# A change to a kernel

A Trainium2 kernel in Tile. Each change is traced through the code before it is run; then its result is given, and at the end why.

## The inputs

From the reference program:

~~~python
D_MODEL = 1024
BATCH = 1
SEQ = 256
DEPTH = 2
SSM_WIDTH = 512
SSM_GROUP = 16
SSM_GROUPS = SSM_WIDTH // SSM_GROUP
SSM_STATE = 64
LOG_DT_MIN = math.log(1e-3)
LOG_DT_MAX = math.log(1e-1)
ATTN_HEADS = 8
HEAD_DIM = 64
ATTN_WIDTH = ATTN_HEADS * HEAD_DIM
Q_BLOCK = 128
D_FF = 2816
FFN_RES = 0.5
N_SUB = 3
RMS_EPS = 1e-6
IN_WIDTH = SSM_WIDTH + 3 * ATTN_WIDTH + ATTN_HEADS + 2 * D_MODEL
kernel_name = "hybrid_s5_fox_macaron_adaln"
_drawn_inputs = setup_inputs
def setup_inputs(seed: int = 0) -> dict:
    key = jax.random.key(seed)
    ks = jax.random.split(key, 24)
    f32 = jnp.float32
    nrm = lambda k, shape, s: jax.random.normal(k, shape, f32) * s
    D, G, P, N = D_MODEL, SSM_GROUPS, SSM_STATE, SSM_GROUP
    a_im_init = jnp.pi * jnp.arange(P, dtype=f32)
    return {
        "x": nrm(ks[0], (BATCH, SEQ, D), 1.0),
        "c": nrm(ks[1], (BATCH, D), 1.0),
        "mod_w": nrm(ks[2], (DEPTH, D, N_SUB * 3 * D), 0.5 * D ** -0.5),
        "mod_b": nrm(ks[3], (DEPTH, N_SUB * 3 * D), 0.01),
        "norm_pre": 1.0 + nrm(ks[4], (DEPTH, N_SUB, D), 0.02),
        "norm_post": 1.0 + nrm(ks[5], (DEPTH, N_SUB, D), 0.02),
        "ffn_w_in": nrm(ks[6], (DEPTH, 2, D, 2 * D_FF), D ** -0.5),
        "ffn_w_out": nrm(ks[7], (DEPTH, 2, D_FF, D), D_FF ** -0.5),
        "mix_w_in": nrm(ks[8], (DEPTH, D, IN_WIDTH), D ** -0.5),
        "forget_b": 3.0 + nrm(ks[9], (DEPTH, ATTN_HEADS), 0.5),
        "ssm_a_re": -0.5 + nrm(ks[10], (DEPTH, G, P), 0.01),
        "ssm_a_im": a_im_init + nrm(ks[11], (DEPTH, G, P), 0.01),
        "ssm_log_dt": jax.random.uniform(ks[12], (DEPTH, G), f32, LOG_DT_MIN, LOG_DT_MAX),
        "ssm_b_re": nrm(ks[13], (DEPTH, G, P, N), (2 * N) ** -0.5),
        "ssm_b_im": nrm(ks[14], (DEPTH, G, P, N), (2 * N) ** -0.5),
        "ssm_c_re": nrm(ks[15], (DEPTH, G, N, P), (2 * P) ** -0.5),
        "ssm_c_im": nrm(ks[16], (DEPTH, G, N, P), (2 * P) ** -0.5),
        "ssm_d": nrm(ks[17], (DEPTH, SSM_WIDTH), 1.0),
        "glu_w": nrm(ks[18], (DEPTH, SSM_WIDTH, 2 * D), SSM_WIDTH ** -0.5),
        "attn_w_out": nrm(ks[19], (DEPTH, ATTN_WIDTH, D), ATTN_WIDTH ** -0.5),
        "mix_w_out": nrm(ks[20], (DEPTH, D, D), D ** -0.5),
    }
def setup_inputs(seed=0):
    import zlib
    import numpy as np
    out = dict(_drawn_inputs(seed))
    spreads = {}
    factors = {'mod_b': 2.841,
     'norm_pre': 4.477,
     'norm_post': 5.63,
     'ssm_a_re': 64.0,
     'ssm_a_im': 27.776,
     'ssm_log_dt': 30.368,
     'ssm_b_re': 38.92,
     'ssm_b_im': 39.496,
     'ssm_c_re': 37.52,
     'ssm_c_im': 38.72}
    for name, (base, spread) in spreads.items():
        noise = np.random.default_rng([zlib.crc32(name.encode()), seed]).standard_normal(out[name].shape)
        drawn = base * np.exp(spread * noise) if base else spread * noise
        out[name] = __import__('jax').numpy.asarray(drawn.astype(out[name].dtype))
    for name, factor in factors.items():
        out[name] = (out[name] * factor).astype(out[name].dtype)
    return out
~~~

## The kernel

This version passes the check below. Parts that the changes do not touch are left out, as marked.

~~~python
import inspect
import numpy as np
import concourse.bacc as bacc
import concourse.bass as bass
import concourse.tile as tile
from concourse import bass_utils, mybir
F32 = mybir.dt.float32
F32R = mybir.dt.float32r
I32 = mybir.dt.int32
AF = mybir.ActivationFunctionType
ALU = mybir.AluOpType
AX = mybir.AxisListType
P = 128
D = 1024
SEQ = 256
NL = 2
FF = 2816
NU = FF // 256
TAIL = 4
H = 8
DH = 64
EPS = 1e-6
ROOT = 32.0
NEG = -1e30
MAGIC = 12582912.0
RAW = 11
SLOTS = 42
AHEAD = 6
HELD = 4
DEEP = 10
SPREAD = ((0, -4), (14, -10), (4, -12))
HOLD = 0.6
KEPT = {"ffn": 10, "mix0": 7, "mix1": 24, "mix2": 23, "mix3": 14, "mix4": 11}
TABLES = (11, 8)
TICKS = (1, 2)
FIRST = 1
TURN = 0.8
FRESH = 1.0
SLACK = 0.3
HASTE = 0.9
NEAR = 1
LATER = 4
SCAN, GELU, MERGE, TR = 0.5, 0.95, 0.5, 1.5
ENG = {mybir.EngineType.PE, mybir.EngineType.DVE, mybir.EngineType.Activation, mybir.EngineType.SP, mybir.EngineType.Pool}
CHUNK = {"u": 0, "q": 512, "k": 1024, "v": 1536, "ga0": 2056, "ga1": 2568, "gb0": 3080, "gb1": 3592}
def sub_weights(l, s, first=False):
    if s != 1:
        f = s // 2
        fi = lambda i: [("fi", l, f, i, j) for j in range(4)]
        fo = lambda i: [("fo", l, f, 2 * i), ("fo", l, f, 2 * i + 1)]
        if first:
            out = []
            for i in range(4, NU):
# ... lines 54 to 64 left out
    for c in ("v", "ga0", "q", "k", "u", "ga1", "gb0", "gb1"):
        out += [("mi", l, c, j) for j in range(4)]
    out += [("ao", l, k) for k in range(4)]
    for n in range(2):
        out += [("gl", l, n, k) for k in range(4)]
    out += [("mo", l, k) for k in range(8)]
    return out
def vec(l, s, r):
    return [("mod", l, s, r, b) for b in range(8)]
def stream_order():
    order = []
    first = [("mod", 0, 0, r, k) for k in range(8) for r in (1, 0)]
    order += first[0:2] + [("fi", 0, 0, 0, 0)] + first[2:4]
    for n in range(1, 16):
        order += [("fi", 0, 0, n % 4, n // 4)] + first[3 + n:4 + n]
    mods = [
        vec(0, 0, 2) + vec(0, 1, 1) + vec(0, 1, 0),
        vec(0, 2, 1) + vec(0, 2, 0) + vec(0, 1, 2),
# ... lines 83 to 86 left out
    ]
    mods[2] += vec(1, 2, 1) + vec(1, 2, 0)
    for g in range(6):
        l, s = divmod(g, 3)
        w = sub_weights(l, s, g == 0)
        m = mods[g]
        lo, hi = SPREAD[0 if g == 0 else 1 + s % 2]
        hi += len(w)
        at = [lo + (hi - lo) * i // len(m) for i in range(len(m))]
        n = 0
        for i, key in enumerate(w):
            while n < len(m) and at[n] <= i:
                order.append(m[n])
                n += 1
            order.append(key)
        assert n == len(m)
    return order
class Timed:
    def __init__(self, plan, name, eng):
        self.plan, self.name, self.eng = plan, name, eng
    def __getattr__(self, op):
        f = getattr(self.eng, op)
        def call(*a, **k):
            r = f(*a, **k)
            outs = [k.get("out", a[0] if a else None), k.get("accum_out")]
            aps = [x for x in (*a, *k.values()) if isinstance(x, bass.AP)]
            self.plan.issue(self.name, op, [x for x in outs if isinstance(x, bass.AP)], aps, a)
            return r
        return call
class Task:
    def __init__(self, plan, gen, rank):
        self.plan, self.gen, self.rank, self.done = plan, gen, rank, False
        plan.tasks.append(self)
        self.at = 0.0
        plan.run(self)
    def request(self):
        return self.eng, self.at
    def run(self):
        self.eng = None
        try:
            self.eng, *deps = next(self.gen)
            if self.eng == "wait":
                self.on = deps[0]
            else:
                self.at = self.plan.ready(deps)
        except StopIteration:
            self.done, self.eng = True, None
            self.at = max(self.plan.clk[e] for e in ("dve", "act")) + self.plan.LATENCY
            self.plan.tasks.remove(self)
class Plan:
    LATENCY = 0.2
    DRAIN = 0.12
    SETS = {AF.Silu: 0, AF.Exp: 1, AF.Gelu_apprx_tanh: 2}
    def __init__(self):
        self.clk = dict.fromkeys(("pe", "dve", "act", "pool", "dma"), 0.0)
        self.times, self.tasks, self.untimed = {}, [], set()
        self.busy = False
        self.floor, self.set, self.last = None, 0, set()
    def ready(self, deps, eng=None):
        at = lambda t, e: 0.0 if e == eng else t
        return max((d if isinstance(d, float) else at(*self.times.get(d.tensor.name, (0.0, eng))) for d in deps),
                   default=0.0)
# ... lines 149 to 181 left out
    def run(self, task):
        busy, self.busy = self.busy, True
        task.run()
        self.busy = busy
# ... lines 186 to 203 left out
    def pace(self):
        while not self.busy:
            t = self.pick(self.clk["pe"])
            if t is None:
                return
            self.run(t)
    def advance(self, cond):
        while not cond():
            t = self.pick(1e9)
            assert t is not None
            self.run(t)
    def finish(self, task):
        while not task.done:
            if task.eng == "pe":
                self.clk["pe"] = max(self.clk["pe"], task.at)
                self.run(task)
            elif task.eng == "wait":
                self.finish(task.on)
                self.run(task)
            else:
                self.advance(lambda: task.done or task.eng in ("pe", "wait"))
    def tick(self, most=9):
        for t in list(self.tasks):
            eng, at = t.request()
            if eng == "pe" and at <= self.clk["pe"] + 0.2 and most:
                self.run(t)
                most -= 1
class Part:
    def __init__(self, plan, request, run, rank):
        self.request, self.run, self.get_rank = request, run, rank
        plan.tasks.append(self)
    rank = property(lambda self: self.get_rank())
class Later:
    def __init__(self, plan, vector):
        self.plan, self.vector, self.ops = plan, vector, []
    def __getattr__(self, op):
        return lambda *a, **k: self.ops.append((getattr(self.vector, op), a, k))
    def run(self):
        end = 0.0
        while self.ops:
            if self.plan.clk["dve"] >= end:
                yield "dve",
                end = self.plan.clk["dve"] + TURN
            f, a, k = self.ops.pop(0)
            f(*a, **k)
            f = a = k = None
    def mix(self, a, b):
        na, nb = len(a), len(b)
        i = j = 0
        while i < na or j < nb:
            if j == nb or i < na and i * nb <= j * na:
                self.ops.append(a[i])
                i += 1
            else:
                self.ops.append(b[j])
                j += 1
    def take(self):
        ops, self.ops = self.ops, []
        return ops
class Stream:
    def __init__(self, kb, ws, order):
        self.kb, self.ws, self.order, self.plan = kb, ws, order, kb.plan
        self.dma = 0
        self.kept = KEPT["ffn"]
        self.hurry, self.over = None, []
        self.raw, self.mods, self.split = [], [], []
        self.live, self.fresh = {}, set()
        ahead = lambda: 0.4 if len(self.fresh) < NEAR else 1 if len(self.fresh) < AHEAD else 4
        Part(self.plan, self.hi_at, self.hi, ahead)
        Part(self.plan, self.lo_at, self.lo, ahead)
        Part(self.plan, self.mod_at, self.mod, self.mod_rank)
    def pump(self, most=None):
        kb, most = self.kb, most or RAW
        while self.dma < len(self.order) and len(self.raw) + len(self.mods) < most and self.used() < self.room():
            key = self.order[self.dma]
            t = kb.r4(f"raw{self.dma}")
            self.plan.floor = self.over[-DEEP] if len(self.over) >= DEEP else 0.0
            kb.nc.sync.dma_start(t, self.ws[self.dma])
            self.plan.floor = None
            (self.mods if key[0] == "mod" else self.raw).append((key, t))
            self.dma += 1
    def used(self):
        return len(self.raw) + len(self.mods) + 2 * (len(self.live) + len(self.split))
    def room(self):
        return SLOTS - self.kept - (TABLES[self.kb.stage] if self.kb.stage is not None else 0)
    def hi_at(self):
        if not self.raw or self.used() >= self.room() and len(self.fresh) + len(self.split) > 1:
            return None, 0.0
        return "act", self.plan.ready([self.raw[0][1]])
    def hi(self, early=False):
        key, t = self.raw.pop(0)
        hi = self.kb.r4("hi", F32R)
        if early:
            self.kb.nc.vector.tensor_copy(hi, t)
        else:
            self.kb.nc.scalar.activation(hi, t, AF.Copy)
        self.split.append((key, t, hi))
        self.pump()
    def lo_at(self):
        return ("dve", self.plan.ready([self.split[0][2]])) if self.split else (None, 0.0)
    def lo(self):
        key, t, hi = self.split.pop(0)
        lo = self.kb.r4("lo", F32R)
        self.kb.nc.vector.tensor_tensor(lo, t, hi, op=ALU.subtract)
        self.live[key] = hi, lo
        self.fresh.add(key)
        self.over.append(self.plan.clk["dve"])
    def mod_at(self):
        return ("dve", self.plan.ready([self.mods[0][1]])) if self.mods else (None, 0.0)
    def mod_rank(self):
        if self.mods and self.mods[0][0][1:3] == (0, 0) and self.mods[0][0][4] < FIRST:
            return 0
        return self.hurry if self.hurry is not None else 1 if len(self.mods) >= HELD else 3
    def mod(self):
        self.kb.mod_piece(*self.mods.pop(0))
        self.over.append(self.plan.clk["dve"])
        self.pump()
    def need(self, key):
        if key not in self.live:
            self.plan.advance(lambda: key in self.live)
        self.fresh.discard(key)
        return self.live[key]
    def done(self, key):
        del self.live[key]
        self.pump()
class Engines:
    def __init__(self, plan, nc):
        self.tensor = Timed(plan, "pe", nc.tensor)
        self.vector = Timed(plan, "dve", nc.vector)
        self.scalar = Timed(plan, "act", nc.scalar)
        self.gpsimd = Timed(plan, "pool", nc.gpsimd)
        self.sync = Timed(plan, "dma", nc.sync)
        self.raw = nc
class Kern:
    def __init__(self, tc, I, out, order):
        self.plan = Plan()
        self.tc, self.nc, self.I, self.out = tc, Engines(self.plan, tc.nc), I, out
        self.rows, self.vecs, self.xr, self.stage, self.bt = {}, {0, 1}, {}, None, None
        self.order = order
        self.n = 0
    def r4(self, name, dtype=F32, shape=(P, D)):
        self.n += 1
        return self.r4p.tile(list(shape), dtype, tag="r4", name=f"{name}_{self.n}")
    def sm(self, name, w=16):
        self.n += 1
        return self.smp.tile([P, 16], F32, tag="sm", name=f"{name}_{self.n}")[:, 0:w]
    def psum(self, name):
        self.n += 1
        return self.psp.tile([P, D], F32, tag="ps", name=f"{name}_{self.n}")
    def task(self, gen, rank=0):
        return Task(self.plan, gen, rank)
    def finish(self, task):
        self.plan.finish(task)
    def tick(self, most=9):
        self.plan.tick(most)
    def mm3(self, out, lh, ll, rh, rl, first, last):
        mm = self.nc.tensor.matmul
        mm(out, lh, rh, start=first, stop=False)
        mm(out, lh, rl, start=False, stop=False)
        mm(out, ll, rh, start=False, stop=last)
    def mod_piece(self, key, t):
# ... lines 365 to 381 left out
    def mod_finish(self, l, s, r, bs):
        v = self.nc.vector
        i, n = 9 * l + 3 * s + r, 3 * l + s
        at = lambda t, k: t[:, 8 * k + bs.start:8 * k + bs.stop]
        col = at(self.mc, i)
        v.tensor_tensor(col, col, at(self.mb, i), op=ALU.add)
        if r == 1:
            v.scalar_tensor_tensor(col, col, 1.0, at(self.npre, n), op0=ALU.add, op1=ALU.mult)
        elif r == 2:
            v.scalar_tensor_tensor(col, col, 1.0 if s == 1 else 0.5, at(self.npost, n), op0=ALU.mult, op1=ALU.mult)
    def mod_rows(self, i):
        nc = self.nc
        n = 8 if i == 17 else 24
        yield "pe", self.plan.clk["dve"] + 0.2
        ps = self.psum("gT")
        nc.tensor.transpose(ps[0:n, 0:P], self.mc[:, 8 * i:8 * i + n], self.ident)
        t = self.r4("gT")
        nc.vector.tensor_copy(t[0:n, 0:P], ps[0:n, 0:P])
        nc.sync.dma_start(self.scr[("g", i)], t[0:n, 0:P])
# ... lines 401 to 413 left out
    def sumsq(self, src, junk, name):
        ss = self.sm(name)
        self.nc.scalar.activation(junk, src, AF.Square, accum_out=ss[:, 0:1])
        return ss
    def rstd(self, ss, g=None):
        g = g or self.nc.gpsimd
        g.tensor_scalar(ss[:, 1:2], ss[:, 0:1], D * EPS, None, op0=ALU.add)
        g.tensor_tensor(ss[:, 2:3], ss[:, 1:2], self.mhalf, op=ALU.pow)
        return ss[:, 2:3]
# ... lines 423 to 439 left out
    def x_need(self, m, k):
        if (m, k) not in self.xr:
            self.plan.advance(lambda: (m, k) in self.xr)
        return self.xr[m, k]
    def x_parts(self, m, k):
        for i in (0, 1) if m is None else (m,):
            t = self.x_need(i, k)
            self.plan.clk["pe"] = max(self.plan.clk["pe"], t)
        i = slice(0, 2) if m is None else m
        return self.xh[:, i, k, :], self.xl[:, i, k, :]
    def x_done(self, m, k):
        self.xr[m, k] = self.plan.clk["dve"] + self.plan.LATENCY
    def pre_split(self, m, xn, l, s):
# ... lines 453 to 458 left out
        hi = []
        for k in range(8):
            sl = slice(k * P, k * P + P)
            nc.scalar.activation(self.xh[:, m, k, :], pt[:, sl], AF.Identity, bias=self.mc[:, c + k:c + k + 1])
            hi.append(self.plan.clk["act"] + self.plan.LATENCY)
        def split():
            for k in range(8):
                yield "dve", hi[k]
                sl = slice(k * P, k * P + P)
                nc.vector.scalar_tensor_tensor(self.xl[:, m, k, :], pt[:, sl], self.mc[:, c + k:c + k + 1],
                                               self.xh[:, m, k, :], op0=ALU.add, op1=ALU.subtract)
                self.x_done(m, k)
# ... lines 471 to 485 left out
    def transpose_split(self, m, src):
        nc = self.nc
        pt = self.psum("mt")
        for k in range(8):
            self.xr.pop((m, k), None)
            nc.tensor.transpose(pt[:, k * P:(k + 1) * P], src[k // 4][:, (k % 4) * P:(k % 4) * P + P], self.ident)
        def split():
            for b in range(2):
                s = slice(512 * b, 512 * b + 512)
                oh = self.xh[:, m, 4 * b:4 * b + 4, :].rearrange("p k t -> p (k t)")
                ol = self.xl[:, m, 4 * b:4 * b + 4, :].rearrange("p k t -> p (k t)")
                yield "act", pt
                nc.scalar.activation(oh, pt[:, s], AF.Copy, scale=0.5)
                yield "dve", self.plan.clk["act"] + self.plan.LATENCY
                nc.vector.scalar_tensor_tensor(ol, pt[:, s], 0.5, oh, op0=ALU.mult, op1=ALU.subtract)
                for k in range(4 * b, 4 * b + 4):
                    self.x_done(m, k)
        self.task(split())
# ... lines 504 to 536 left out
    def settled(self, i):
        t = self.ht.get(i)
        return not isinstance(t, Task) or t.done
    def unit(self, i):
        if isinstance(self.ht[i], Task):
            self.finish(self.ht[i])
        return self.ht[i]
    def ffn_nat(self, i, m, hook=None):
        nc = self.nc
        mm = nc.tensor.matmul
# ... lines 547 to 550 left out
        for j in range(4):
            key = ("fi", self.l, self.s // 2, i, j)
            wh, wl = self.st.need(key)
            for kk in range(2):
# ... lines 555 to 558 left out
                mm(o, lh, wl[:, w], start=False, stop=False)
                mm(o, ll, wh[:, w], start=False, stop=k == 7)
            if m == 1:
                self.st.done(key)
            if hook:
                hook(j == 3)
        def act():
            hm = h[:, 256 * m:256 * m + 256]
            yield "act", ps
            nc.scalar.activation(hm, o[:, 0:256], AF.Silu)
            yield "dve", h
            nc.vector.tensor_tensor(hm, hm, o[:, 256:512], op=ALU.mult)
        self.fps[i][2] = self.task(act())
    def ffn_turn(self, i, m):
# ... lines 573 to 580 left out
        del self.fps[i]
        def split():
            ht = self.r4("ht", F32R)
            src = ps.rearrange("p (m f t) -> p m f t", m=2, f=4)[:, :, 0:2, :]
            hi, lo = (ht[:, 512 * c:512 * c + 512].rearrange("p (f m t) -> p m f t", f=2, m=2) for c in range(2))
            yield "act", ps
            nc.scalar.activation(hi, src, AF.Copy)
            yield "dve", ht
            nc.vector.tensor_tensor(lo, src, hi, op=ALU.subtract)
            self.ht[i] = ht
        self.ht[i] = self.task(split())
    def out_piece(self, y, lh, ll, w, first, last):
        mm = self.nc.tensor.matmul
        wh, wl = w
        for n in range(2):
            mm(y[:, 512 * n:512 * n + 512], lh, wh[:, 512 * n:512 * n + 512], start=first, stop=False)
        for n in range(2):
            mm(y[:, 512 * n:512 * n + 512], lh, wl[:, 512 * n:512 * n + 512], start=False, stop=False)
        for n in range(2):
            mm(y[:, 512 * n:512 * n + 512], ll, wh[:, 512 * n:512 * n + 512], start=False, stop=last)
    def ffn_out(self, i, ms):
        l, f = self.l, self.s // 2
        ht = self.unit(i)
        for c in range(2):
            key = ("fo", l, f, 2 * i + c)
            w = self.st.need(key)
            if c == 1 and len(ms) == 2:
                self.tick()
            for m in ms:
                a = c * 256 + m * P
                self.out_piece(self.y[m], ht[:, a:a + P], ht[:, 512 + a:512 + a + P], w,
                               i == 0 and c == 0, i == NU - 1 and c == 1)
            if ms[-1] == 1:
# ... lines 614 to 616 left out
    def ffn_begin(self, hook):
        self.fps, self.ht = {}, {}
        self.ffn_nat(0, 0)
        self.ffn_nat(1, 0, hook)
    def ffn_outs(self, i):
        if i == 0:
            self.y = [self.psum("y0"), self.psum("y1")]
        self.ffn_out(i, [0, 1])
# ... lines 625 to 643 left out
    def ffn_first(self):
        self.ht = {}
        self.ffn_in([0, 1, 2, 3])
        self.xnt = None
        self.wf = self.task(self.forget_w(), 2)
        self.tables = self.task(self.s5_tables(0), TR)
        for i in range(4, NU):
            self.ffn_outs(i - 4)
            self.ffn_in([i])
            if i == NU - 5:
                self.st.hurry = 1
            self.tick()
    def ffn_tail(self, m, hook=None):
        if m == 1 and hook is None:
            self.ffn_end(self.last)
            return
        for i in range(NU - TAIL, NU):
            self.ffn_out(i, [m])
            if hook and i > NU - TAIL:
                hook(i == NU - 1)
    def ffn_end(self, row):
        l, f = self.l, self.s // 2
        mm = self.nc.tensor.matmul
# ... lines 667 to 697 left out
    def end_half(self, n, y, t, ss, row):
        nc = self.nc
        w = slice(512 * n, 512 * n + 512)
        yield "act", y
        nc.scalar.activation(t[:, w], y, AF.Square, accum_out=ss[n][:, 0:1])
        yield "dve", y, row
        nc.vector.tensor_tensor(t[:, w], y, row[:, w], op=ALU.mult)
# ... lines 705 to 721 left out
        mm = self.nc.tensor.matmul
# ... lines 723 to 752 left out
    def mix_vg(self, m, hook=None):
        nc = self.nc
        h = slice(512 * m, 512 * m + 512)
        for c, ps in zip(("v", "ga0"), self.pvg):
            self.proj_nat(ps[:, h], c, m, hook if c == "ga0" else None)
            if c == "v":
                nc.scalar.activation(self.v[:, h], ps[:, h], AF.Copy)
            else:
                nc.scalar.activation(self.sga[0][:, h], ps[:, h], AF.Tanh, scale=0.5)
    def mix_begin(self, hook):
        self.st.kept = KEPT["mix0"]
        self.v = self.r4("v")
        self.pvg = [self.psum(c) for c in ("v", "ga0")]
        self.sga = [self.r4("sga0")]
        self.sgb = []
        self.mix_vg(0, hook)
    def gates(self, c, tiles):
        ps = self.psum(c)
        yield from self.proj_both(ps, c)
        t = self.r4(c)
        self.nc.scalar.activation(t, ps, AF.Tanh, scale=0.5)
        tiles.append(t)
    def fill(self, cond, begun=False):
        while self.fillers and not cond() and (self.begun() or not begun):
            self.fill_one()
    def fill_one(self):
        if next(self.fillers[0], True):
            self.fillers.pop(0)
    def begun(self):
        return self.fillers and inspect.getgeneratorstate(self.fillers[0]) == inspect.GEN_SUSPENDED
    def past(self, task):
        return lambda: task.done and task.at <= self.plan.clk["pe"] + SLACK
    def there(self, *tiles):
        return lambda: self.plan.ready(tiles) <= self.plan.clk["pe"] + SLACK
    def scratch_in(self, name, key):
        t = self.r4(name)
        self.nc.sync.dma_start(t, self.scr[key])
        return t
    def mix_body(self):
        nc, l = self.nc, self.l
        mm = nc.tensor.matmul
# ... lines 794 to 809 left out
        def transposes(j):
            if j == 1:
                for m in range(2):
                    nc.tensor.transpose(pf[:, 512 + 8 * m:520 + 8 * m], ft[0:8, P * m:P * m + P], self.ident[0:8, 0:8])
                forget.append(self.task(self.log_sigmoid(pf[:, 512:528], lf)))
        self.proj_t(ps, "q", transposes)
        qt = self.r4("qt")
        nc.scalar.activation(qt, ps, AF.Copy, scale=DH ** -0.5)
# ... lines 818 to 820 left out
        kt = self.r4("kt")
        nc.scalar.activation(kt, ps, AF.Copy)
        self.finish(forget[0])
        ps = self.psum("cum")
# ... lines 825 to 829 left out
        self.tick()
        if self.tables.done and not self.bt:
            self.load_tables()
        self.st.kept = KEPT["mix1"] - (0 if self.bt else LATER)
        pu = self.psum("u")
        self.proj_t(pu, "u", lambda j: j == 0 and self.forget_rows(ps))
# ... lines 836 to 840 left out
        sc = self.scores(0, qt, kt)
        while not self.tables.done and self.fillers:
            self.tick(1)
            if not self.tables.done:
                self.fill_one()
        self.finish(self.tables)
        bt, dt = self.bt
        self.bt = None
        self.fill(self.past(sc[2]))
        self.finish(spread)
        self.probs_t(sc)
        self.at = self.r4("ath", F32R), self.r4("atl", F32R)
        self.values(0, sc)
        sc = self.scores(1, qt, kt)
        self.fill(lambda: self.begun() and self.there(*bt[0], *bt[1])())
        sl = lambda j: slice(P * (j % 8), P * (j % 8) + P)
        vr, vi = self.psum("vr"), self.psum("vi")
        for j in range(16):
            for c, o in ((0, vr), (1, vi)):
                mm(o[:, 64 * j:64 * j + 64], bt[c][j // 8][:, sl(j)], u[:, 64 * j:64 * j + 64], start=True, stop=True)
        bt = None
# ... lines 862 to 864 left out
        scan = self.task(self.scan(vr, vi, cs, s), SCAN)
        vr = vi = cs = o = None
        self.fill(self.past(sc[2]), True)
        self.probs_t(sc)
        self.fill(self.there(sc[1]), True)
        value = self.values(1, sc)
        sc = None
        yg, late, begun = [], [], []
        def later_terms():
            yg.extend([self.r4("yg"), self.r4("ygh", F32R), self.r4("ygl", F32R)])
            sr, si = s
            for h in range(2):
                for j in range(8 * h, 8 * h + 8):
                    o = ys[0][:, 64 * j + 1:64 * j + 64]
                    mm(o, ct[0][h][:, sl(j)], sr[:, 64 * j:64 * j + 63], start=False, stop=False)
                    mm(o, ct[1][h][:, sl(j)], si[:, 64 * j:64 * j + 63], start=False, stop=j % 8 == 7)
                if h == 1:
                    sr = si = o = None
                    ct.clear()
                    s.clear()
                    self.st.kept = KEPT["mix3"]
                late.append(self.task(self.gelu(h, ys[0], yg), GELU))
                yield
        def states(force=False):
            if len(late) == 2 or not begun and not force and not self.past(scan)():
                return
            if not begun:
                self.finish(scan)
                if not ys:
                    self.fillers.remove(chunks)
                    next(chunks)
                begun.append(later_terms())
            next(begun[0])
        self.fill(self.past(value), True)
        self.finish(value)
        sc = self.scores(2, qt, kt)
        self.fill(lambda: not self.inputs, True)
        self.plan.advance(lambda: not self.inputs)
        ys = []
        def chunks(dt, u):
            ys.append(self.psum("ys"))
            for j in range(16):
                mm(ys[0][:, 64 * j:64 * j + 64], dt[j // 8][:, sl(j)], u[:, 64 * j:64 * j + 64],
                   start=j % 8 == 0, stop=False)
            yield True
        chunks = chunks(dt, u)
        dt = u = None
        self.fillers.append(chunks)
        ct = [[self.scratch_in("c", ("c", l, c, h)) for h in range(2)] for c in range(2)]
        self.st.kept = KEPT["mix2"]
        self.fill(self.past(sc[2]))
        states()
# ... lines 917 to 930 left out
            self.fill_one()
        self.finish(value)
        merges = []
        for m in range(2):
            yb = self.psum("yb")
            for k in range(4):
                key = ("ao", l, k)
                w = self.st.need(key)
                a = k * 256 + m * P
                self.out_piece(yb, self.at[0][:, a:a + P], self.at[1][:, a:a + P], w, k == 0, k == 3)
                if m == 1:
                    self.st.done(key)
                states()
            merges.append(self.task(self.gate_b(m, yb), MERGE))
            yb = None
        while len(late) < 2:
            states(True)
        begun.clear()
        ys.clear()
        self.at = self.nb = self.v = None
        self.st.kept = KEPT["mix4"]
        turned = []
        for n, ms in ((0, (0, 1)), (1, (0,)), (1, (1,))):
            z = {m: self.psum("z") for m in ms}
            for k in range(4):
                key = ("gl", l, n, k)
                w = self.st.need(key)
                if n == 1 and ms == (1,) and k > 1 and not turned and self.past(merges[0])():
                    turned.append(self.transpose_split(0, [t[:, 0:512] for t in self.sga]))
                if n == 0 and k % 2 == 0:
                    self.finish(late[k // 2])
                    if k == 2:
                        yg.pop(0)
                for m in ms:
                    a = k * 256 + m * P
                    self.out_piece(z[m], yg[-2][:, a:a + P], yg[-1][:, a:a + P], w, k == 0, k == 3)
                if ms[-1] == 1:
                    self.st.done(key)
            for m in ms:
                self.finish(merges[m])
            merges[ms[-1]] = self.task(self.merge(n, z), MERGE)
            z = None
            if ms[-1] == 1:
                self.tick()
        if not turned:
            self.finish(merges[0])
            self.transpose_split(0, [t[:, 0:512] for t in self.sga])
        self.merged = merges[1]
    def load_tables(self):
        bt = [[self.scratch_in("bt", ("bt", self.l, c, h)) for h in range(2)] for c in range(2)]
        dt = [self.r4("d") for h in range(2)]
        for h in range(2):
            j = 16 * self.l + 8 * h
            self.nc.sync.dma_start(dt[h].rearrange("p (j x) -> p j x", j=8), self.scr["d"][:, j:j + 8, :])
        self.bt = bt, dt
        self.st.kept = KEPT["mix1"]
    def spread(self, ps, u):
        nc = self.nc
        psv = ps.rearrange("p (a c t) -> p a c t", a=4, t=4)
        uv = u.rearrange("p (a b c) -> p a b c", a=4, b=4)
        for t in range(4):
            for b in range(4):
                o, i = uv[32 * t:32 * t + 32, :, b, :], psv[32 * b:32 * b + 32, :, :, t]
                if b < 3:
                    yield "act", ps
                    nc.scalar.activation(o, i, AF.Copy)
                else:
                    yield "dve", ps
                    nc.vector.tensor_copy(o, i)
    def forget_rows(self, ps):
        nc = self.nc
        nc.tensor.transpose(ps[0:16, 512:640], self.cq, self.ident)
        ct = self.r4("cumt")
        nc.vector.tensor_scalar(ct[0:16, 0:P], ps[0:16, 512:640], -1.0, None, op0=ALU.mult)
        row = self.scr[("nb", self.l)]
        nc.sync.dma_start(row, ct[0:16, 0:P])
        flat = row.rearrange("(m h) s -> m (h s)", m=2)
        self.nb = [self.r4(n) for n in ("nbd0", "nbp", "nbd1")]
        nc.sync.dma_start(self.nb[1], flat[0:1, :].to_broadcast([P, D]))
        nc.sync.dma_start(self.nb[2], flat[1:2, :].to_broadcast([P, D]))
    def gate_b(self, m, yb):
        for n in range(2):
            yield "dve", yb
            sb = self.sgb[n][:, 512 * m:512 * m + 512]
            self.nc.vector.scalar_tensor_tensor(sb, sb, 1.0, yb[:, 512 * n:512 * n + 512], op0=ALU.add, op1=ALU.mult)
    def merge(self, n, z):
        nc = self.nc
        for m, ps in z.items():
            yield "act", ps
            t = self.r4("tz")[:, 0:512]
            sa, sb = (g[n][:, 512 * m:512 * m + 512] for g in (self.sga, self.sgb))
            nc.scalar.activation(t, ps[:, 512:1024], AF.Tanh, scale=0.5)
            yield "dve", t
            nc.vector.scalar_tensor_tensor(t, t, 1.0, ps[:, 0:512], op0=ALU.add, op1=ALU.mult)
            nc.vector.scalar_tensor_tensor(sa, sa, 1.0, t, op0=ALU.add, op1=ALU.mult)
            nc.vector.scalar_tensor_tensor(sa, sa, 0.5, sb, op0=ALU.mult, op1=ALU.add)
# ... lines 1027 to 1065 left out
    def mask_nb(self):
        tt = self.nc.vector.tensor_tensor
        d0, p, d1 = (t.rearrange("p (h s) -> p h s", h=H) for t in self.nb)
        mask = self.mask[:, None, :].to_broadcast([P, H, P])
        for o, i in ((d0, p), (d1, d1)):
            yield "dve", i
            tt(o, i, mask, op=ALU.add)
    def scan(self, vr, vi, cs, out):
# ... lines 1074 to 1082 left out
        ops = [(zr, c, vr, ALU.mult), (t, s, vi, ALU.mult), (zi, c, vi, ALU.mult), (zr, zr, t, ALU.add),
               (t, s, vr, ALU.mult), (zi, zi, t, ALU.subtract), (zr, r, zr, None), (zi, r, zi, None),
               (t, s, zi, ALU.mult), (zi, c, zi, ALU.mult), (s, s, zr, ALU.mult), (zr, c, zr, ALU.mult),
               (zi, zi, s, ALU.add), (zr, zr, t, ALU.subtract)]
        vr = vi = None
        while ops:
            o, a, b, op = ops.pop(0)
            self.inputs = len(ops) > 8
            yield "dve", a, b
            if op is None:
                v.tensor_tensor_scan(o, a, b, 0.0, op0=ALU.mult, op1=ALU.add)
            else:
                v.tensor_tensor(o, a, b, op=op)
        out += [zr, zi]
    def gelu(self, h, ys, out):
        nc = self.nc
        w = slice(512 * h, 512 * h + 512)
        y, hi, lo = (t[:, w] for t in out)
        yield "act", ys
        g = self.r4("g")[:, 0:512]
        nc.scalar.activation(g, ys[:, w], AF.Gelu_apprx_tanh)
        gv = g.rearrange("p (a b c) -> p a b c", a=2, b=4)
        yv = y.rearrange("p (a c t) -> p a c t", a=2, t=4)
        for b in range(4):
            for t in range(4):
                o, i = yv[32 * b:32 * b + 32, :, :, t], gv[32 * t:32 * t + 32, :, b, :]
                if t:
                    yield "act", g
                    nc.scalar.activation(o, i, AF.Copy)
                else:
                    yield "dve", g
                    nc.vector.tensor_copy(o, i)
        yield "act", y
        nc.scalar.activation(hi, y, AF.Copy)
        yield "dve", hi
        nc.vector.tensor_tensor(lo, y, hi, op=ALU.subtract)
    def scores(self, jt, qt, kt):
        mm = self.nc.tensor.matmul
        ps = self.psum("sc")
        for m in range(2):
            for h in range(2):
                s = slice(64 * h, 64 * h + 64)
                o = 512 * h + 128 * m
                mm(ps[:, o:o + 128 + 128 * m], qt[s, 256 * jt + 128 * m:256 * jt + 128 * m + 128],
                   kt[s, 256 * jt:256 * jt + 128 + 128 * m], start=True, stop=True)
        lg = self.r4("lg")
        return ps, lg, self.task(self.softmax(jt, ps, lg))
    def softmax(self, jt, ps, lg):
        nc = self.nc
        st = self.sm("st")
        if not self.masked.done:
            yield "wait", self.masked
        yield "dve", ps
        for h in range(2):
            hd = 2 * jt + h
            for b in range(3):
                q = self.cq[:, 8 * (b > 0) + hd:8 * (b > 0) + hd + 1]
# ... lines 1140 to 1155 left out
        for m in range(2):
            for h in range(2):
                i = 2 * m + h
                o = slice(512 * h + 128 * m, 512 * h + 128 + 256 * m)
                nc.scalar.activation(lg[:, o], lg[:, o], AF.Copy, scale=st[:, 12 + i:13 + i])
    def probs_t(self, sc):
        nc = self.nc
        ps, lg, softmax = sc
        self.finish(softmax)
        for h in range(2):
            for b in range(3):
                o = slice(512 * h + 128 * b, 512 * h + 128 * b + 128)
                nc.tensor.transpose(ps[:, o], lg[:, o], self.ident)
        v2 = lambda t: t.rearrange("p (h s) -> p h s", h=2)[:, :, 0:384]
        nc.scalar.activation(v2(lg), v2(ps), AF.Copy)
    def values(self, jt, sc):
        nc = self.nc
        mm = nc.tensor.matmul
        ps, pt, _ = sc
        for b in range(3):
            for h in range(2):
                hd = 2 * jt + h + 8 * (b > 1)
                o = 896 if b else 384
                mm(ps[64 * h:64 * h + 64, o:o + 128], self.v[:, 64 * hd:64 * hd + 64],
                   pt[:, 512 * h + 128 * b:512 * h + 128 * b + 128], start=b < 2, stop=b != 1)
        def split():
            src = ps.rearrange("p (m t) -> p m t", m=2)[:, :, 384:512]
            oh, ol = (t[:, 256 * jt:256 * jt + 256].rearrange("p (m t) -> p m t", m=2) for t in self.at)
            yield "act", ps
            nc.scalar.activation(oh, src, AF.Copy)
            yield "dve", self.plan.clk["act"] + self.plan.LATENCY
            nc.vector.tensor_tensor(ol, src, oh, op=ALU.subtract)
        return self.task(split(), 0.2)
    def s5_scalars(self):
        v = Later(self.plan, self.nc.vector)
        W = 32
        T = self.r4("s5t").rearrange("p (n w) -> p n w", w=W)
        used = [0]
        def new():
            used[0] += 1
            return T[:, used[0] - 1, :]
        tt = lambda o, a, b, op: v.tensor_tensor(o, a, b, op=op)
        ts = lambda o, a, c, op, c2=None, op2=None: v.tensor_scalar(o, a, c, c2, op0=op, op1=op2) if op2 else v.tensor_scalar(o, a, c, None, op0=op)
        stt = lambda o, a, c, b, op0, op1: v.scalar_tensor_tensor(o, a, c, b, op0=op0, op1=op1)
        A, S, M = ALU.add, ALU.subtract, ALU.mult
        are, aim, ldt = (self.s5p[:, i, :] for i in range(3))
# ... lines 1202 to 1206 left out
        def exp(out, x):
            k, r, p, t4 = x1, x2, x3, x4
            ts(r, x, -87.0, ALU.max, 88.0, ALU.min)
            ts(k, r, 1.4426950408889634, M, MAGIC + 127.0, A)
            ts(t4, k, MAGIC + 127.0, S)
            stt(r, t4, -0.693359375, r, M, A)
            stt(r, t4, 2.12194440e-4, r, M, A)
            ts(p, r, 1.9875691500e-4, M)
            for c in (1.3981999507e-3, 8.3334519073e-3, 4.1665795894e-2, 1.6666665459e-1, 5.0000001201e-1):
                stt(p, p, c, r, A, M)
            tt(p, p, r, M)
            tt(p, p, r, A)
            ts(p, p, 1.0, A)
            v.tensor_scalar(k.bitcast(I32), k.bitcast(I32), 23, None, op0=ALU.logical_shift_left)
            tt(out, p, k, M)
# ... lines 1222 to 1224 left out
        def part1():
            ts(lre, are, -1e-4, ALU.min)
            exp(dt, ldt)
        def part1e():
            tt(e, lre, dt, M)
            exp(e, e)
# ... lines 1231 to 1261 left out
        def product(out, a, b):
            tt(tp, a, b, M)
            tt(t3, a[:, 0], b[:, 1], M)
            tt(t4, a[:, 1], b[:, 0], M)
            tt(out[:, 0], t1, t2, S)
            tt(out[:, 1], t3, t4, A)
        def square(out, a, xp=None):
            x = tp if xp is None else xp
            tt(x, a, a, M)
            tt(out[:, 1], a[:, 0], a[:, 1], M)
            tt(out[:, 0], x[:, 0], x[:, 1], S)
            tt(out[:, 1], out[:, 1], out[:, 1], A)
        act = lambda *a, **k: v.ops.append((self.nc.scalar.activation, a, k))
        NP_, LP, LI, NI = (self.spw[:, i] for i in range(4))
        def powers(i):
            return self.spw[:, 1:3, i, :]
        def part3():
            tt(LP[:, 0, :], e, cth, M)
            tt(LI[:, 0, :], e, sth, M)
            square(powers(1), powers(0))
            product(powers(2), powers(1), powers(0))
            square(powers(3), powers(1))
            act(NP_, LP, AF.Copy, scale=-1.0)
            act(NI, LI, AF.Copy, scale=-1.0)
            r4 = self.sr4.rearrange("p l j -> p (l j)")
            tt(t1, e, e, M)
            tt(r4, t1, t1, M)
        def part4():
            unit = up
            for i in range(7):
                out = wp if i == 0 else self.sw4[:, i - 1]
                square(zp, unit, xp)
                tt(xp, zp, zp, M)
                tt(x1, x1, x2, A)
                ts(x1, x1, -0.5, M, 1.5, A)
                tt(out, zp, x1[:, None, :].to_broadcast([P, 2, W]), M)
                unit = out
# ... lines 1299 to 1314 left out
        def part6():
            for i in range(3):
                act(self.srv[:, :, i, :], self.spw[:, 1:4, 2 - i, :], AF.Copy)
        def part(*fs):
            for f in fs:
                f()
            return v.take()
# ... lines 1322 to 1329 left out
    def s5_w(self, l):
        v = Later(self.plan, self.nc.vector)
        M, A, S = ALU.mult, ALU.add, ALU.subtract
# ... lines 1333 to 1355 left out
    def spill(self, key, t, cols=slice(0, D)):
        self.nc.sync.dma_start(self.scr[key][:, cols], t)
    def expand(self, dst, src, neg=0):
        for g in range(2):
            yield "act", src
            self.nc.scalar.activation(dst[:, :, :, g, :], src, AF.Copy, scale=self.half[:, 2 * neg + g:2 * neg + g + 1])
    def s5_load(self, l):
        self.bc = self.r4("bc")
        self.nc.sync.dma_start(self.bc, self.I["s5bc"][l])
    def s5_b(self, l):
        v = self.nc.vector
        M, A = ALU.mult, ALU.add
# ... lines 1368 to 1421 left out
    def s5_c(self, l):
        v3 = lambda c: self.bc[:, 512 + 256 * c:768 + 256 * c].rearrange("p (j n) -> p j n", j=16)
        self.cp = [self.r4(n).rearrange("p (j s n) -> p j s n", j=16, s=4) for n in ("cpr", "cpi")]
        yield from self.powers(self.cp, 0, 4, (v3(0), v3(1)), [self.spw[:, n, :, 16 * l:16 * l + 16] for n in (1, 3, 3, 0)],
                    self.r4("ct"))
# ... lines 1427 to 1441 left out
        mm = nc.tensor.matmul
# ... lines 1443 to 1456 left out
    def s5_place(self, l, kt):
        k = kt.rearrange("p (q x) -> p q x", q=4)
        d = self.scr["d"][:, 16 * l:16 * l + 16, :].rearrange("p (q j) x -> p q j x", q=4)
        for s in range(4):
            for j in range(4):
                self.nc.sync.dma_start(d[32 * s:32 * s + 32, :, j, 32 * s:], k[32 * j:32 * j + 32, :, 0:P - 32 * s])
# ... lines 1463 to 1492 left out
    def run(self):
        tc, nc, I = self.tc, self.nc, self.I
        pool = tc.tile_pool
        with (tc.manual_schedule(engines=ENG), pool(name="cst", bufs=1) as cst, pool(name="r4p", bufs=SLOTS) as self.r4p,
              pool(name="smp", bufs=16) as self.smp,
              pool(name="psp", bufs=4, space=bass.MemoryType.PSUM) as self.psp):
            self.x = [cst.tile([P, D], F32, name=f"x{m}") for m in range(2)]
            self.xh = cst.tile([P, 2, 8, P], F32R, name="xh")
            self.xl = cst.tile([P, 2, 8, P], F32R, name="xl")
            self.crow = cst.tile([P, D], F32, name="crow")
            kc = cst.tile([P, 476], F32, name="kc")
            self.ident, cols, self.pre = kc[:, 0:128], kc[:, 128:372], kc[:, 468:476]
            self.s5p = kc[:, 372:468].rearrange("p (i w) -> p i w", i=3)
            small = cst.tile([P, 56], F32, name="small")
            cm = cst.tile([P, 3, P], F32, name="cm")
            self.spw = cst.tile([P, 4, 4, 32], F32, name="spw")
            self.srv = cst.tile([P, 3, 3, 32], F32, name="srv")
            self.sq = cst.tile([P, 3, 32], F32, name="sq")
            self.sw4 = cst.tile([P, 6, 2, 32], F32, name="sw4")
            self.sr4 = cst.tile([P, 2, 16], F32, name="sr4")
            self.mc = cst.tile([P, 144], F32, name="mc")
            self.plan.untimed = {t.tensor.name for t in (self.xh, self.xl, self.mc)}
            self.mhalf = cst.tile([P, 1], F32, name="mhalf")
            wfh = cst.tile([P, 2, 64], F32R, name="wfh")
            wfl = cst.tile([P, 2, 64], F32R, name="wfl")
# ... lines 1518 to 1545 left out
            def heat(n):
                for i in range(n):
                    nc.tensor.matmul(pw[:, 0:512], warm[:, 0:P], warm[:, 0:512], start=True, stop=True)
# ... lines 1549 to 1566 left out
            def keep(h, src):
                yield "act", src
                t = self.r4("xnt").rearrange("p (k m t) -> p k m t", k=4, m=2)
                nc.scalar.activation(t, src, AF.Copy)
                self.xnt[h] = t
# ... lines 1572 to 1584 left out
            def forget_w():
                wf = self.r4("wf")[:, 0:128].rearrange("p (l n) -> p l n", l=2)
                nc.sync.dma_start(wf, I["wf"])
                yield "act", wf
                nc.scalar.activation(wfh, wf, AF.Copy)
                yield "dve", wfh
                nc.vector.tensor_tensor(wfl, wf, wfh, op=ALU.subtract)
# ... lines 1592 to 1618 left out
    def hook(self, task, go):
        state = [False]
        def call(last):
            if state[0]:
                return
            if not last and not (task.done and task.at <= self.plan.clk["pe"]):
                return
            self.finish(task)
            go()
            state[0] = True
        return call
# ... lines 1630 to 1653 left out
def layout(a, order):
    f32 = np.float32
    ws = np.empty((len(order), P, D), f32)
    for i, key in enumerate(order):
# ... lines 1658 to 1665 left out
    small[:, 24:56] = np.tile(np.eye(32), (4, 1))
# ... lines 1667 to 1680 left out
def kernel(**inputs):
# ... lines 1682 to 1685 left out
    I = {k: nc.dram_tensor(k, list(v.shape), F32, kind="ExternalInput").ap() for k, v in ins.items()}
    out = nc.dram_tensor("out", [2, P, D], F32, kind="ExternalOutput")
# ... lines 1688 to 1694 left out
~~~

## The check

Each version is built for the chip and then run in the instruction-level simulator with its race detector on. The run must end, and the outputs must be finite and agree with the reference within bounds. A version can fail by a data race, a semaphore race, a deadlock, NaN or inf, wrong values, a read of memory that it has not written, or a refusal by the build. The simulator fills memory that was never written with NaN and refuses most reads of bytes that still belong to an earlier tile. Tile gives a tile its slot at its first write; tiles of one tag take their slots in the order in which the code first writes them, while other ready work may be reordered; a deadlock over slots is found when the kernel is built. The race detector takes semaphore waits and drains, with what follows from them, as order. Queue order serves between TensorE's matmuls and transposes, except in the row-tile case below; on another engine it does not order a compute instruction's write after an earlier compute instruction's read, whatever the distance. It also counts as data races, when nothing orders them, two engines on one PSUM bank and 32-partition quadrant, reads included; two matmuls from different row tiles of one tiling mode into one bank and quadrant; and two Pool instructions in which different Q7 cores both read or both write the same 16 partitions, the cores being counted from each operand's start partition. A wait on an engine's compute instruction covers its earlier compute instructions. Most reads of SBUF or PSUM bytes last written under another tensor's name are refused, padding included.

## Change 1, to the kernel above

~~~diff
--- before.py
+++ after.py
@@ -101,6 +101,8 @@
             order.append(key)
         assert n == len(m)
     return order
+def plain(key):
+    return key[1] == 0 and key[0] in ("ao", "gl")
 class Timed:
     def __init__(self, plan, name, eng):
         self.plan, self.name, self.eng = plan, name, eng
@@ -267,7 +269,7 @@
         self.kept = KEPT["ffn"]
         self.hurry, self.over = None, []
         self.raw, self.mods, self.split = [], [], []
-        self.live, self.fresh = {}, set()
+        self.live, self.fresh, self.whole = {}, set(), 0
         ahead = lambda: 0.4 if len(self.fresh) < NEAR else 1 if len(self.fresh) < AHEAD else 4
         Part(self.plan, self.hi_at, self.hi, ahead)
         Part(self.plan, self.lo_at, self.lo, ahead)
@@ -280,10 +282,14 @@
             self.plan.floor = self.over[-DEEP] if len(self.over) >= DEEP else 0.0
             kb.nc.sync.dma_start(t, self.ws[self.dma])
             self.plan.floor = None
-            (self.mods if key[0] == "mod" else self.raw).append((key, t))
+            if plain(key):
+                self.live[key] = t
+                self.whole += 1
+            else:
+                (self.mods if key[0] == "mod" else self.raw).append((key, t))
             self.dma += 1
     def used(self):
-        return len(self.raw) + len(self.mods) + 2 * (len(self.live) + len(self.split))
+        return len(self.raw) + len(self.mods) + 2 * (len(self.live) + len(self.split)) - self.whole
     def room(self):
         return SLOTS - self.kept - (TABLES[self.kb.stage] if self.kb.stage is not None else 0)
     def hi_at(self):
@@ -325,6 +331,7 @@
         return self.live[key]
     def done(self, key):
         del self.live[key]
+        self.whole -= plain(key)
         self.pump()
 class Engines:
     def __init__(self, plan, nc):
@@ -591,6 +598,10 @@
         self.ht[i] = self.task(split())
     def out_piece(self, y, lh, ll, w, first, last):
         mm = self.nc.tensor.matmul
+        if ll is None:
+            for n in range(2):
+                mm(y[:, 512 * n:512 * n + 512], lh, w[:, 512 * n:512 * n + 512], start=first, stop=last)
+            return
         wh, wl = w
         for n in range(2):
             mm(y[:, 512 * n:512 * n + 512], lh, wh[:, 512 * n:512 * n + 512], start=first, stop=False)
@@ -849,7 +860,7 @@
         self.fill(self.past(sc[2]))
         self.finish(spread)
         self.probs_t(sc)
-        self.at = self.r4("ath", F32R), self.r4("atl", F32R)
+        self.at = [self.r4("at")] if l == 0 else [self.r4("ath", F32R), self.r4("atl", F32R)]
         self.values(0, sc)
         sc = self.scores(1, qt, kt)
         self.fill(lambda: self.begun() and self.there(*bt[0], *bt[1])())
@@ -871,7 +882,9 @@
         sc = None
         yg, late, begun = [], [], []
         def later_terms():
-            yg.extend([self.r4("yg"), self.r4("ygh", F32R), self.r4("ygl", F32R)])
+            yg.append(self.r4("yg"))
+            if l:
+                yg.extend([self.r4("ygh", F32R), self.r4("ygl", F32R)])
             sr, si = s
             for h in range(2):
                 for j in range(8 * h, 8 * h + 8):
@@ -937,7 +950,7 @@
                 key = ("ao", l, k)
                 w = self.st.need(key)
                 a = k * 256 + m * P
-                self.out_piece(yb, self.at[0][:, a:a + P], self.at[1][:, a:a + P], w, k == 0, k == 3)
+                self.out_piece(yb, *self.halves(self.at, a), w, k == 0, k == 3)
                 if m == 1:
                     self.st.done(key)
                 states()
@@ -959,11 +972,11 @@
                     turned.append(self.transpose_split(0, [t[:, 0:512] for t in self.sga]))
                 if n == 0 and k % 2 == 0:
                     self.finish(late[k // 2])
-                    if k == 2:
+                    if k == 2 and l:
                         yg.pop(0)
                 for m in ms:
                     a = k * 256 + m * P
-                    self.out_piece(z[m], yg[-2][:, a:a + P], yg[-1][:, a:a + P], w, k == 0, k == 3)
+                    self.out_piece(z[m], *self.halves(yg[-2:], a), w, k == 0, k == 3)
                 if ms[-1] == 1:
                     self.st.done(key)
             for m in ms:
@@ -976,6 +989,9 @@
             self.finish(merges[0])
             self.transpose_split(0, [t[:, 0:512] for t in self.sga])
         self.merged = merges[1]
+    def halves(self, ts, a):
+        out = [t[:, a:a + P] for t in ts]
+        return out if len(out) == 2 else (out[0], None)
     def load_tables(self):
         bt = [[self.scratch_in("bt", ("bt", self.l, c, h)) for h in range(2)] for c in range(2)]
         dt = [self.r4("d") for h in range(2)]
@@ -1097,7 +1113,7 @@
     def gelu(self, h, ys, out):
         nc = self.nc
         w = slice(512 * h, 512 * h + 512)
-        y, hi, lo = (t[:, w] for t in out)
+        y, *parts = (t[:, w] for t in out)
         yield "act", ys
         g = self.r4("g")[:, 0:512]
         nc.scalar.activation(g, ys[:, w], AF.Gelu_apprx_tanh)
@@ -1112,10 +1128,12 @@
                 else:
                     yield "dve", g
                     nc.vector.tensor_copy(o, i)
-        yield "act", y
-        nc.scalar.activation(hi, y, AF.Copy)
-        yield "dve", hi
-        nc.vector.tensor_tensor(lo, y, hi, op=ALU.subtract)
+        if parts:
+            hi, lo = parts
+            yield "act", y
+            nc.scalar.activation(hi, y, AF.Copy)
+            yield "dve", hi
+            nc.vector.tensor_tensor(lo, y, hi, op=ALU.subtract)
     def scores(self, jt, qt, kt):
         mm = self.nc.tensor.matmul
         ps = self.psum("sc")
@@ -1180,9 +1198,12 @@
                    pt[:, 512 * h + 128 * b:512 * h + 128 * b + 128], start=b < 2, stop=b != 1)
         def split():
             src = ps.rearrange("p (m t) -> p m t", m=2)[:, :, 384:512]
-            oh, ol = (t[:, 256 * jt:256 * jt + 256].rearrange("p (m t) -> p m t", m=2) for t in self.at)
+            oh, *ol = (t[:, 256 * jt:256 * jt + 256].rearrange("p (m t) -> p m t", m=2) for t in self.at)
             yield "act", ps
             nc.scalar.activation(oh, src, AF.Copy)
+            if not ol:
+                return
+            ol, = ol
             yield "dve", self.plan.clk["act"] + self.plan.LATENCY
             nc.vector.tensor_tensor(ol, src, oh, op=ALU.subtract)
         return self.task(split(), 0.2)
~~~

### Trace

**1. The diff, in order.**
- `plain(key)`: true for layer-0 keys of kind "ao" and "gl", 4 + 8 = 12 pieces.
- `Stream`: a counter `whole`. `pump` puts a plain piece straight into `live` as one raw F32 tile of tag "r4". `used` subtracts `whole`, and `done` lowers it.
- `out_piece`: with `ll is None`, one matmul per 512-column half.
- `mix_body`: `self.at` becomes one F32 tile for l == 0, `yg` one tile instead of three, and the pop is kept only for layer 1. Both call sites go through `halves`.
- `gelu` and the `split` of `values`: the low and high parts are made only if tiles exist for them.

**2. Operands of the new matmul.** The rhs `w` is the tile `t = kb.r4(f"raw{self.dma}")`, F32, [128, 1024]. The lhs is a [128, 128] slice of "at" or "yg", both created with the default F32. The kernel already multiplies F32 by F32 in `scores` (`qt`, `kt`). No F32R operand is left in this path: `self.at` for l == 0 is `[self.r4("at")]`, and `yg.append(self.r4("yg"))` is also F32. Each output is 512 fp32 columns, 2 KiB, exactly one bank. This is legal.

**3. Accumulation flags.** For "ao", k = 0: two matmuls, on columns 0–511 and 512–1023, each `start=True, stop=False`. k = 1 and 2 have neither flag, and k = 3 has `stop=True`. Each half lies in its own bank of `yb`, so each start clears only its own bank. For "gl" with n == 0, `z` holds two PSUM tiles, each with its own pair of banks, and the same sequence runs. The Trainium skill's PSUM page requires the first matmul of a group to clear and the rest not to; that holds. The sum hi·hi + hi·lo + lo·hi is replaced by the full product of the unsplit values, which can only be nearer the reference.

**4. Unpacking.** `halves(self.at, a)` with one tile gives `(out[0], None)`, with two a list of two; both star into exactly `lh, ll`. For l == 0, `yg[-2:]` on a one-element list is that element. For l == 1, before the pop `yg` has three entries and the last two are ygh and ygl; after `pop(0)` at n == 0, k == 2 the same two remain. With `if k == 2 and l` the single layer-0 tile is never popped. The closure variable `l` is set at the top of `mix_body`, and `later_terms` does not assign it.

**5. Are "at" bytes written before they are read?** `split` writes columns 256·jt to 256·jt + 255 with the ACT copy under the name "at"; jt = 0..3 covers 1024. The read at k uses 256k + 128m. The generator returns right after the ACT copy, so the task is done one step earlier than before. Visible code finishes `value` before the "ao" loop; the jt = 2 and 3 calls are partly in left-out lines, but those lines did not change and previously had to emit a longer task. Closed by `self.finish(value)`.

**6. Are "yg" bytes complete?** `gelu(h)` writes `y` in 16 copies. b = 0..3 picks partitions 32b..32b+31, and t = 0..3 the interleaved column t of each group; at t = 0 DVE, otherwise ACT. First trip: b 0, t 0, partitions 0–31. Last: b 3, t 3, partitions 96–127. Together they fill 512 columns on 128 partitions. Formerly the ACT copy `hi` and the DVE subtract `lo` read `y`; now PE reads it directly. `self.finish(late[k // 2])` at k = 0 and k = 2 places all 16 copies in the code before the matmuls on columns 0–511 and 512–1023. Tile then derives the PE wait from both ACT and DVE writers. The `late` list has length two by `while len(late) < 2: states(True)`. No wait was lost without a new one derived.

**7. Is a plain piece's DMA awaited?** `need` returns at once because the key is in `live` from the issue of the DMA. The plan's clock is only an estimate; the actual order is the tile dependency between the `sync.dma_start` and the matmul, so there is no race.

**8. Slot accounting.** A plain live piece counts 2·1 − 1 = 1, and it holds one slot. `done` deletes it and subtracts `True`, so the net change is −1. A layer-1 "ao" key has `plain` false and counts 2. After the twelve pieces `whole` is 0. For l == 0 the kept tiles fall: at 2 to 1, yg 3 to 1.

**9. Does leaving the RAW limit matter?** Plain pieces do not enter `raw`, so once the stream reaches "ao" one `pump` can load all twelve, bounded by `used() < room()`. The danger is a pump under a loose room followed by a rise of `kept`. Under mix0 with a table stage of 11, room is 42 − 7 − 11 = 24. After "k", 16 "mi" pieces remain. To reach "ao" with raw below 11, at least six are split: 12 + 10 = 22 slots, leaving two plain tiles. That is harmless. With no stage, room is 35 and the twelve could fit, 34 slots, before `kept` rises to 24. That needs nine or so fresh pieces when some `mods` are also held, whereas beyond `AHEAD = 6` the split falls to rank 4. `pick` and `s5_tables` are partly left out, so this cannot be excluded, but no printed line makes it happen.

**10. After the rise.** In mix1 room is 18 and in mix2 it is 19. Pumping stops there, so plain tiles plus kept stay within 42. Could plain tiles starve a needed "mi" piece? `hi_at` refuses only if `len(self.fresh) + len(self.split) > 1`; plain keys are never in `fresh`, so with no other fresh piece the split is still permitted past the room, with the same excess of two as before. Pieces are consumed in stream order, so the needed one is at the front.

**11. Can `need` of a plain key fail its assertion?** All pieces before it in the stream are consumed or live. If the room is full, earlier plain keys fill it, and the first of them is the one needed. Each `done` then calls `pump`, which loads the next. "mo" pieces come after every "gl" in `order`, so none can hold back a plain DMA. Closed by the order in `sub_weights`.

**12. Lifetimes.** Local `w` now keeps one tile until the next `need`, formerly two. Generators drop `y` and `parts` at their end. Nothing is held longer, except that the single "yg" lives to the end of `mix_body`, where formerly two did.

**13. Weighing.** Values, shapes, flags and unpacking all close. The riskiest new access is PE's direct read of "yg", closed by `self.finish(late[k // 2])`. The remaining doubt is a slot cycle from step 9, possible only under an early pump. The forecast is a pass, with a deadlock as the alternative.

Verdict before the run: it passes the check (chance of passing: 77 in 100).

### Result

The version deadlocked.

~~~text
DeadlockException: Deadlock detected!
Tile hi_522_3632 (needed by I-3633, InstActivation from kernel.py::112) is waiting for a slot of tag 'r4' of pool 'r4p' (bufs=42); all of that tag's slots are held by U_465_3286, at_478_3402, c_512_3589, c_513_3591, c_514_3593, c_515_3595, d_459_3240, d_460_3241, ga1_504_3538, kt_439_3055, lg_507_3555, nbd0_448_3119, nbd1_450_3121, nbp_449_3120, qt_408_2854, r_498_3509, raw148_464_3284, raw149_470_3318, raw151_473_3351, raw153_487_3464, raw154_488_3466, raw156_490_3470, raw158_492_3478, raw159_493_3480, raw161_502_3534, raw162_503_3536, raw163_505_3543, raw164_509_3567, raw165_510_3579, raw166 [cut]
If the tiles on a line above must be live at the same time, raise bufs= for their tag or give some of them another tag.
  line 1709, in kernel: with tile.TileContext(nc) as tc:
~~~

## Trying a fix

`hi_522` waits for a slot of tag r4 while all 42 are held. The holder list is cut after `raw166`; its printed part has fourteen raw tiles and no hi or lo tile. So unsplit weights filled the stream's share. The four c tiles show that `self.st.kept = KEPT["mix2"]` is near: room 42 − 23 = 19, and 23 kept plus 19 weights leaves nothing. Step 10 let `hi_at` split past the room, but a split needs new slots for hi and lo before its raw tile is freed. The plain tiles cannot go first: they wait for "ao" and "gl", behind the gate pieces likely at `raw148` onward. Formerly at most `RAW` = 11 unsplit tiles were held. `self.live[key] = t` takes plain tiles out of that count. A repair can count them again; `pump` alone issues them.

~~~diff
--- before.py
+++ after.py
@@ -277,5 +277,5 @@
     def pump(self, most=None):
         kb, most = self.kb, most or RAW
-        while self.dma < len(self.order) and len(self.raw) + len(self.mods) < most and self.used() < self.room():
+        while self.dma < len(self.order) and len(self.raw) + len(self.mods) + self.whole < most and self.used() < self.room():
             key = self.order[self.dma]
             t = kb.r4(f"raw{self.dma}")
~~~

Raw, mod and plain tiles together stay at 11 or fewer, so with room 19 eight slots remain for hi and lo tiles, as before the change. The new risk is that 11 unused plain tiles stop the stream; but the next needed plain piece is then already live, and each `done` pumps again. "gl" with n == 1 holds only four at once. A later fault in the plain products or in left-out lines could still show; a pass is more likely. Chance of passing: 80 in 100.

The patched version passed the check.

The run confirms that counting plain tiles under `RAW` removes this deadlock and that the change's values pass; the patched version was not run on a chip. The patch cures the fault. It gives up loading all twelve plain pieces ahead in one pump. Placing `raw148` onward at the gate pieces was a guess that rests on left-out lines of `sub_weights`. The message prints 30 of the 42 holders, so the division into 23 kept tiles and 19 weights is inferred from `KEPT` and `room`. `hi_at` still splits past the room without counting free slots. Refusing the split there would not be enough, since the piece that is needed first would stay unsplit; `pump` would have to leave slots for its hi and lo tiles.

## Why change 1 failed

A tile may be asked for while its pool is full only if some held slot can be freed without it. The rule follows from the pool's `bufs=SLOTS` and the program order of first writes within a tag. Before the change, 11 raw or mod tiles plus one fresh pair and one pair in use made 15, below the room, so the split that `hi_at` allows found slots.

On a chip. The build stops while the instructions are being ordered, so no program exists and nothing reaches a chip.

The trace in hindsight. Step 10 went wrong. It said the split is "still permitted past the room, with the same excess of two as before", and that "plain tiles plus kept stay within 42". The bound of 42 may hold, but filling to exactly 42 leaves nothing for that excess, which had been affordable because `RAW` left spare slots whenever `fresh` and `split` were nearly empty. Adding `KEPT`, `room` and one hi, 23 + 19 + 1, would have shown 43. That the needed piece is at the front does not give it a slot.

Step 9 asked about `RAW`, but tested only an early pump before the rise of `kept`; the patched version shows that counting plain tiles under the limit removes the deadlock. Step 13 repeated the omission: its "possible only under an early pump" is false, because filling the room of 19 under `mix2` is enough. Step 12 said that nothing but "yg" is held longer; a plain raw tile now keeps its slot until its last matmul, where formerly it was free once its `lo` was made.

To carry over. When a change lets tiles bypass a count limit such as `RAW` and the `fresh` guard, add reserve, full room and the excess that `hi_at` still allows, including lo while raw is held, and compare the sum with the pool's slots. If the sum is larger, look for a holder whose slot is freed without the new tile.
